# A change to a kernel

A Trainium2 kernel in raw Bass. Each change is traced through the code before it is run; then its result is given, and at the end why.

## The inputs

From the reference program:

~~~python
D_MODEL = 1024
BATCH = 1
SEQ = 256
DEPTH = 2
HEAD_DIM = 64
ATT_HEADS = D_MODEL // HEAD_DIM
ATT_WIDTH = ATT_HEADS * HEAD_DIM
ROT_DIM = HEAD_DIM // 4
ROPE_THETA = 500000.0
DILATED_PATTERNS = ((128, 1), (512, 4), (2048, 16))
MAX_REACH = 2048
Q_BLOCK = 128
SSM_WIDTH = D_MODEL // 2
SSM_GROUP = 16
SSM_GROUPS = SSM_WIDTH // SSM_GROUP
SSM_STATE = 64
POOL_WIDTH = 2 * D_MODEL
POOL_WINDOWS = (2, 4, 8, 16)
POOL_GROUP = POOL_WIDTH // len(POOL_WINDOWS)
EVEN_IN = 4 * ATT_WIDTH + 2 * SSM_WIDTH
EVEN_OUT = ATT_WIDTH + SSM_WIDTH
ODD_IN = 2 * POOL_WIDTH
N_EVEN = (DEPTH + 1) // 2
N_ODD = DEPTH // 2
RMS_EPS = 1e-6
RET_HEAD_DIM = 128
RET_WIDTH = D_MODEL // 2
RET_HEADS = RET_WIDTH // RET_HEAD_DIM
HGRN_HEAD_DIM = 128
HGRN_WIDTH = D_MODEL - RET_WIDTH
HGRN_HEADS = HGRN_WIDTH // HGRN_HEAD_DIM
MIX_WIDTH = RET_WIDTH + HGRN_WIDTH
IN_WIDTHS = [RET_WIDTH] * 4 + [HGRN_WIDTH] * 5
IN_COLS = sum(IN_WIDTHS)
RET_CHUNK = 128
HGRN_CHUNK = 64
ROPE_BASE = 10000.0
def setup_inputs(seed=0):
    out = dict(first_inputs(seed))
    for name, value in second_inputs(seed + 1).items():
        if name != "x":
            out[name + "_2"] = value
    return out
def setup_inputs(seed=0):
    import zlib
    import numpy as np
    out = dict(_drawn_inputs(seed))
    spreads = {}
    factors = {'ssm_a_re': 8.0,
     'ssm_glu_b': 5.917,
     'norm1_g_2': 2.822,
     'ret_norm_g_2': 6.363,
     'hgrn_norm_g_2': 6.573,
     'lower_bounds_2': 8.0,
     'norm2_g_2': 4.292,
     'final_norm_g_2': 2.832}
    for name, (base, spread) in spreads.items():
        noise = np.random.default_rng([zlib.crc32(name.encode()), seed]).standard_normal(out[name].shape)
        drawn = base * np.exp(spread * noise) if base else spread * noise
        out[name] = __import__('jax').numpy.asarray(drawn.astype(out[name].dtype))
    for name, factor in factors.items():
        out[name] = (out[name] * factor).astype(out[name].dtype)
    return out
~~~

## The kernel

This version passes the check below. Parts that the changes do not touch are left out, as marked.

~~~python
from contextlib import ExitStack
import math
import numpy as np
import concourse.bass as bass
from concourse import mybir
F32 = mybir.dt.float32
F32R = mybir.dt.float32r
U8 = mybir.dt.uint8
ALU = mybir.AluOpType
ACT = mybir.ActivationFunctionType
X = mybir.AxisListType.X
P = 128
S = 256
# ... lines 14 to 48 left out
for _name, _n in [("ident", P), ("attmask", 3 * P), ("rope_c", NT * 8), ("rope_s", NT * 8), ("block_start", SB), ("not_first", SB), ("none", 3 * 32),
# ... lines 50 to 52 left out
NCON = _at
def constants():
    con = np.zeros((P, NCON), np.float32)
    put = lambda name, a: con.__setitem__((slice(None), slice(*CON[name])), np.asarray(a, np.float32).reshape(P, -1))
    put("ident", np.eye(P))
# ... lines 58 to 78 left out
    pool = np.zeros((P, 4, 3 * P), np.float32)
# ... lines 80 to 88 left out
    masks = np.zeros((P, LEVELS, P), np.float32)
# ... lines 90 to 93 left out
    return con, pool.reshape(P, -1), decay.reshape(P, -1), masks.reshape(P, -1)
# ... lines 95 to 109 left out
def build(nc, a, out):
    with ExitStack() as ctx:
# ... lines 112 to 115 left out
        WORK = 17920
        BOARD = WORK + DC * S
        shared = [("ring", [P, RING, SLOT]), ("xs", [P, NT, D]), ("board", [P, BOARD])]
        with ExitStack() as names:
            ring, xs, board = [names.enter_context(nc.sbuf_tensor(n, shape, F32)) for n, shape in shared]
        ring_r, xs_r, board_r = [sb(n + "_parts", shape, F32R) for n, shape in shared]
        work, work_r = board[:, 0:WORK], board_r[:, 0:WORK]
# ... lines 123 to 126 left out
        con = sb("con", [P, NCON])
# ... lines 128 to 135 left out
        def cn(name):
            lo, hi = CON[name]
            return con[:, lo:hi]
        ident = cn("ident")
# ... lines 140 to 179 left out
        escT = area(15104, "p (h k n) -> p h k n", h=2, k=3, n=P)
        scale = area(15872, "p (h i n) -> p h i n", h=2, i=NT, n=P)
        nmax = area(16384, "p (h i) -> p h i", h=HEADS, i=NT)
        esum = area(16416, "p (h i) -> p h i", h=HEADS, i=NT)
        erec = area(16448, "p (h i) -> p h i", h=HEADS, i=NT)
        attT = xs[:].rearrange("p i (c s) -> p (i c) s", s=S)
        x0_hi = ring_r[:, RING - 1, 0:2048].rearrange("p (c s) -> p c s", c=DC)
        x0_lo = ring_r[:, RING - 1, 2048:4096].rearrange("p (c i s) -> p c i s", c=DC, i=NT)
        yg_hi = work_r[:, 0:1024].rearrange("p (c s) -> p c s", c=4)
        yg_lo = work_r[:, 16896:17920].rearrange("p (c i s) -> p c i s", c=4, i=NT)
        m0_hi = work_r[:, 0:2048].rearrange("p (c s) -> p c s", c=DC)
        m0_lo = work_r[:, 6144:8192].rearrange("p (c s) -> p c s", c=DC)
        gs_hi = work_r[:, 8192:9216].rearrange("p (c s) -> p c s", c=4)
        gs_lo = work_r[:, 9216:10240].rearrange("p (c s) -> p c s", c=4)
        u_tok = area(0, "p (i n) -> p i n", i=NT, n=POOL_W)
        gT = area(4096, "p (c s) -> p c s", c=16, s=S)
        poolm = area(12288, "p (w n) -> p w n", w=4, n=3 * P)
        part = lambda at: work_r[:, at:at + 4096].rearrange("p (c s) -> p c s", c=16)
        mix_hi, mix_lo = part(8192), part(13824)
        g_hi, g_lo = part(0), part(4096)
        x_lo = xs_r[:].rearrange("p i (c s) -> p c i s", c=DC)
        rq_tok = area(0, "p (i n) -> p i n", i=NT, n=512)
        rk_tok = area(1024, "p (i n) -> p i n", i=NT, n=512)
        rv_tok = area(2048, "p (i n) -> p i n", i=NT, n=512)
        v2_tok = area(3072, "p (i n) -> p i n", i=NT, n=512)
        rgT = area(4096, "p (h s) -> p h s", h=RH, s=S)
        hgT = area(16384, "p (h s) -> p h s", h=RH, s=S)
        x_lo2 = work_r[:, 4096:6144].rearrange("p (c i s) -> p c i s", c=DC, i=NT)
        Q2_AT, K2_AT = 6144, 8192
        q2 = area(Q2_AT, "p (d n) -> p d n", d=2, n=RH * S)
        k2 = area(K2_AT, "p (d h s) -> p d h s", d=2, h=RH, s=S)
        qs = area(10240, "p (h s) -> p h s", h=RH, s=S)
        pairs = area(11264, "p (j h t) -> p j h t", j=NT, h=RH, t=P)
        cross = area(12288, "p (j h t) -> p j h t", j=NT, h=RH, t=P)
        DEC_AT = [13312, 15360, 16384, 16896, 17152, 17280, 17344]
        decays = area(13312, "p (d h s) -> p d h s", d=2, h=RH, s=S)
        kdiag = xs[:, 0, :].rearrange("p (h s) -> p h s", h=RH)
        kmix = [xs[:, 0, :], xs[:, 1, :]]
        decay = area(Q2_AT, "p (h i n) -> p h i n", h=RH, i=NT, n=S)
        rqT = area(K2_AT, "p (h s) -> p h s", h=RH, s=S)
        rkT = area(K2_AT + 1024, "p (h s) -> p h s", h=RH, s=S)
        rsc = [area(10240 + 512 * b, "p (i n) -> p i n", i=NT, n=S) for b in range(2)]
        mix = xs
        mT = area(0, "p (c s) -> p c s", c=8, s=S)
        m_hi = work_r[:, 2048:4096].rearrange("p (c s) -> p c s", c=8)
        m_lo = work_r[:, 0:2048].rearrange("p (c s) -> p c s", c=8)
        at = [0]
        def next_area(pattern, **sizes):
            here = at[0]
            n = 1
            for v in sizes.values():
                n *= v
            at[0] += n
            assert at[0] <= EXTRA_AT
            return area(here, pattern, **sizes)
        xeT = next_area("p (k c) -> p k c", k=DC, c=CAP)
        xe = next_area("p (b m) -> p b m", b=2, m=P)
        wsel = next_area("p (i q c) -> p i q c", i=NT, q=4, c=CAP)
        csel = next_area("p (i c) -> p i c", i=NT, c=CAP)
        wselT = next_area("p (i s) -> p i s", i=NT, s=P)
        sgate = next_area("p (n) -> p n", n=256)
        hid = next_area("p (m b) -> p m b", m=P, b=2)
        hidT = next_area("p (b c) -> p b c", b=2, c=P)
        ye = next_area("p (n) -> p n", n=256)
        affT = next_area("p (s) -> p s", s=S)[0:NE]
        selT = next_area("p (s) -> p s", s=S)[0:NE]
        rankT = next_area("p (s) -> p s", s=S)[0:NE]
        top8 = next_area("p (n) -> p n", n=8)[0:NE]
        affe = next_area("p (i e) -> p i e", i=NT, e=NE)
        aff = next_area("p (i e) -> p i e", i=NT, e=NE)
        slot = next_area("p (i e) -> p i e", i=NT, e=NE)
        zeros = work_r[:, 3200:3200 + P]
        stat = sb("stat", [P, 8, 8])
        ones = sb("ones", [P, 1])
        lbt = sb("lbt", [P, 3, RH])
        wr = sb("wr", [P, 2, DC, NE])
        masks = sb("masks", [P, LEVELS, P], U8)
        raw_masks = q_tok[:, 0, :]
        units = []
        def by_columns(w, rows, lo, n):
            return w[0:rows, lo:lo + n].rearrange("(k p) n -> p k n", p=P), rows // P, n
        def by_rows(w, k0, nk):
            return w[k0 * P:(k0 + nk) * P, :].rearrange("(k p) n -> p k n", p=P), nk, w.shape[1]
        wi = a["even_w_in"][0]
        for lo in (4096, 0, 512, 1024, 1536, 2048, 2560, 4608, None, 3072, 3584):
            units.append(by_columns(a["ssm_glu_w"][0], SSM_W, 0, 512) if lo is None else by_columns(wi, D, lo, 512))
        for k0 in (8, 0, 4):
            units.append(by_rows(a["even_w_out"][0], k0, 4))
        for n in range(8):
            units.append(by_columns(a["odd_w_in"][0], D, 512 * n, 512))
        for g in range(4):
            units.append(by_columns(a["pool_w"][0][g], 512, 0, 512))
        for k in range(4):
            units.append(by_rows(a["odd_w_out"][0], 4 * k, 4))
        FIRST2, OUT2, MOE = [], [], []
        for l in range(2):
            FIRST2.append(len(units))
            for lo in (0, 2048, 2560, 3072, 3584, 512, 1024, 4096, 1536):
                units.append(by_columns(a["w_in_2"][l], D, lo, 512))
            OUT2.append(len(units))
            for k in (1, 0):
                units.append(by_rows(a["w_out_2"][l], 4 * k, 4))
            MOE.append(len(units))
            units += [None] * (6 * NE)
        landed = [sem(f"landed{i}") for i in range(RING + EXTRA)]
        unit_done = sem("unit_done")
        WHOLE = (FIRST2[1],)
        SPLIT = [u for u in range(3, len(units)) if units[u] and u not in WHOLE]
        LAST_X = 10
        user, place, high_place, slot_no, count_in, loads = [], [], [], [], [], [0] * (RING + EXTRA)
        extras = []
        for u in range(len(units)):
            extra = [EXTRA_OF[(u - m) % WHEEL] for m in MOE if 0 <= u - m < 6 * NE and (u - m) % WHEEL in EXTRA_OF]
            two = u in SPLIT and 2 * units[u][1] * units[u][2] > SLOT
            extras.append(extra)
            place.append(None if extra else len(user))
            high_place.append(None if extra else place[u] + two)
            user += [] if extra else [u] * (1 + two)
        SWITCH = place[LAST_X + 1]
        def ring_slot(t):
            turn = (t - SWITCH) % RING
            return t % (RING - 1) if t < SWITCH else RING - 1 if turn == RING - 1 else (SWITCH + turn) % (RING - 1)
        for u in range(len(units)):
            slot_no.append(RING + extras[u][0] if extras[u] else ring_slot(place[u]))
            loads[slot_no[u]] += 1
            count_in.append(loads[slot_no[u]])
        POOL_HIGH = [11, 12, 13]
        SCALAR_HIGH = [u for u in SPLIT if u not in POOL_HIGH]
        QUARTERED = [FIRST2[l] + n for l in range(2) for n in (6, 7)]
        def vector_lows(u):
            return sum(4 if v in QUARTERED else 1 for v in SPLIT if v <= u)
        def free_at(t):
            if t < SWITCH + RING - 1:
                return user[t - (RING - 1)] + 1 if t >= RING - 1 else None
            return LAST_X + 1 if t == SWITCH + RING - 1 else user[t - RING] + 1
        def slot_of(u, parts=None):
            _, k, n = units[u]
            of = lambda mem, t, at=0: mem[:, ring_slot(t), at:at + k * n].rearrange("p (k n) -> p k n", k=k)
            if not parts:
                return of(ring, place[u])
            return of(ring_r, high_place[u], SLOT // 2 if high_place[u] == place[u] else 0), of(ring_r, place[u])
        def slot_mem(s):
            return ring[:, s, :] if s < RING else board[:, EXTRA_AT + (s - RING) * SLOT:EXTRA_AT + (s - RING + 1) * SLOT]
# ... lines 323 to 340 left out
        act_own, dve_own, pool_own = sem("act_own"), sem("dve_own"), sem("pool_own")
# ... lines 342 to 423 left out
        zero_set = sem("zero_set")
        csel_sb = sem("csel_sb")
        wsel_sb = sem("wsel_sb")
        gt_ps = sem("gt_ps")
        ge_ps = sem("ge_ps")
# ... lines 429 to 447 left out
        def _(sp):
# ... lines 449 to 451 left out
            sp.dma_start(con[:], a["constants"]).then_inc(small_in, 16)
# ... lines 453 to 503 left out
        def _(gp):
# ... lines 505 to 514 left out
            for w, t in enumerate((q_tok, k_tok)):
                gp.wait_ge(dense_out, 3 + 2 * w)
                hv = t.rearrange("p i (h c) -> p i h c", c=HD)
                for i in range(NT):
# ... lines 519 to 526 left out
                    g.tensor_tensor(x1, t4[0], t4[1], ALU.subtract).then_inc(rope_done, 1)
# ... lines 528 to 536 left out
            g.tensor_tensor(gs_lo, gsT, gs_hi.bitcast(F32), ALU.subtract).then_inc(gs_lo_done, 1)
# ... lines 538 to 545 left out
            for l in range(2):
                for w, t in enumerate((rq_tok, rk_tok)):
                    gp.wait_ge(dense_out, 26 + 11 * l + (1, 8)[w])
                    hv = t.rearrange("p i (h c) -> p i h c", c=RD)
                    for i in range(NT):
# ... lines 551 to 558 left out
                        g.tensor_tensor(x1, t4[0], t4[1], ALU.subtract).then_inc(rot_done, 1)
# ... lines 560 to 563 left out
                with gp.Fori(0, NE) as e:
                    gp.wait_ge(csel_sb, e + (NE * l + 1))
                    gp.wait_ge(gt_ps, e + ((NE + 1) * l + 1))
# ... lines 567 to 573 left out
        def _(act):
# ... lines 575 to 745 left out
            for l in range(2):
# ... lines 747 to 827 left out
                with act.Fori(0, NE) as e:
                    act.wait_ge(unit_done, e * 6 + (MOE[l] + 4))
                    s.activation(sgate, WB[0][:, 0:256], ACT.Silu).then_inc(sg_sb, 1)
                    act.wait_ge(gt_ps, e + ((NE + 1) * l + 2))
# ... lines 832 to 839 left out
        def _(dve):
# ... lines 841 to 854 left out
            def gain_out(i, name, low=None):
# ... lines 856 to 866 left out
                for half in range(2 if low is not None else 0):
# ... lines 868 to 870 left out
                    tt(low[:, c, i, :], xs[:].rearrange("p i (c s) -> p c i s", c=DC)[:, c, i, :],
                       xT_r[:, c, i * P:(i + 1) * P].bitcast(F32), ALU.subtract).then_inc(xT_ready, 1)
# ... lines 873 to 893 left out
            own.link(tt(sm(3), vc("log_dt"), sm(2), ALU.subtract))
# ... lines 895 to 908 left out
            own.link(tt(sm(8), sm(8), sm(10), ALU.subtract))
            tt(sm(9), sm(0), sm(11), ALU.subtract).then_inc(tiny_v, 1)
# ... lines 911 to 915 left out
            own.link(tt(sm(6), sm(4), sm(6), ALU.subtract))
# ... lines 917 to 929 left out
            for i in reversed(range(SL)):
                times(z, sm(3), sm(4))
                z = pair(B_AT + 32 * i)
                own.go(tt(z[:, 0], by_re[:, 0], by_im[:, 1], ALU.subtract))
# ... lines 934 to 947 left out
            own.link(tt(sm(13), sm(13), sm(14), ALU.subtract))
# ... lines 949 to 953 left out
            own.go(tt(z[:, 0], by_re[:, 0], by_im[:, 1], ALU.subtract))
            own.link(stt(z[:, 1], by_im[:, 0], -1.0, by_re[:, 1], ALU.mult, ALU.subtract))
            for d in range(1, SL):
# ... lines 957 to 959 left out
                own.link(tt(z[:, 1], by_re[:, 1], by_im[:, 0], ALU.subtract))
# ... lines 961 to 970 left out
            tt(cs[:, 1, :], cs[:, 1, :], nearest[1], ALU.subtract).then_inc(frac_ready, 1)
            own.settle()
            tt(cs[:, 0, :], cs[:, 0, :], nearest[0], ALU.subtract).then_inc(frac_ready, 1)
# ... lines 974 to 977 left out
            def states(c):
# ... lines 979 to 992 left out
                own.link(tt(by_cos[:, 1, :], st[:, 1, :], by_sin[:, 0, :], ALU.subtract))
# ... lines 994 to 999 left out
                tt(st[:, 0, :], by_cos[:, 0, :], by_sin[:, 1, :], ALU.subtract).then_inc(state_ready, 1)
                tt(st[:, 1, :], by_cos[:, 1, :], by_sin[:, 0, :], ALU.add).then_inc(state_ready, 1)
                dve.wait_ge(state_ready, 2 * c + 2)
            def low_part(u, quarter=None):
# ... lines 1004 to 1008 left out
                if quarter is None:
                    tt(lo, slot_of(u), hi.bitcast(F32), ALU.subtract).then_inc(lo_done, 1)
                    return
                k = slice(units[u][1] * quarter // 4, units[u][1] * (quarter + 1) // 4)
                tt(lo[:, k], slot_of(u)[:, k], hi[:, k].bitcast(F32), ALU.subtract).then_inc(lo_done, 1)
            own.settle()
            dve.wait_ge(x_hi_done, 1)
            tt(x0_lo, xT[:].rearrange("p c (i s) -> p c i s", i=NT),
               x0_hi.bitcast(F32).rearrange("p c (i s) -> p c i s", i=NT), ALU.subtract).then_inc(x_lo_done, 1)
            low_part(3)
            dve.wait_ge(skip_in, 16 * SL)
            for t in range(SSM_TILES):
                dve.wait_ge(within_ps, t // 4 + 1)
                stt(within[t], ident, skip[:, 4 * (t % 4) + t // 4:4 * (t % 4) + t // 4 + 1], WB[2 + t // 4 % 2][:, P * (t % 4):P * (t % 4) + P], ALU.mult,
# ... lines 1023 to 1032 left out
            tt(yg_lo, yg.rearrange("p c (i s) -> p c i s", i=NT), yg_hi.bitcast(F32).rearrange("p c (i s) -> p c i s", i=NT),
               ALU.subtract).then_inc(yg_lo_done, 1)
            low_part(9)
            am = cn("attmask")
            def gated_heads(b):
# ... lines 1038 to 1042 left out
                tt(m0_lo[:, both, :], attT[:, both, :], m0_hi[:, both, :].bitcast(F32), ALU.subtract).then_inc(at_sb, 1)
            between = {2: lambda: low_part(10), 4: lambda: low_part(11), 6: lambda: low_part(12), 7: lambda: low_part(13)}
            for n in range(HEADS // 2 + 1):
# ... lines 1046 to 1063 left out
                if n < HEADS // 2:
                    dve.wait_ge(sc_exp, 4 * n + 4)
                    own.link(v.reciprocal(erec[:, 2 * n:2 * n + 2, :], esum[:, 2 * n:2 * n + 2, :]))
                    tt(scale.rearrange("p h i n -> p (h i) n"), ident.unsqueeze(1).to_broadcast([P, 4, P]),
# ... lines 1068 to 1085 left out
            for g in range(4):
                low_part(16 + g)
                for b in range(2):
# ... lines 1089 to 1091 left out
                    tt(mix_lo[:, c, :], WB[n % 4][:].rearrange("p (c s) -> p c s", c=2), mix_hi[:, c, :].bitcast(F32),
                       ALU.subtract).then_inc(mix_lo_done, 1)
            for g in range(4):
                low_part(20 + g)
            for g, more in enumerate(((24, 25), (), (26,), ())):
# ... lines 1097 to 1105 left out
                tt(g_lo[:, c, :], gT[:, c, :], g_hi[:, c, :].bitcast(F32), ALU.subtract).then_inc(g_lo_done, 1)
# ... lines 1107 to 1109 left out
            tt(lbt[:, 0, :], vc("lb1"), vc("lb0"), ALU.subtract).then_inc(lb_diff, 1)
            v.memset(ones[:], 1.0).then_inc(zero_set, 1)
            for l in range(2):
# ... lines 1113 to 1137 left out
                def operands(n):
                    half = 1 << (n - 2)
                    nb = RH * S // (2 * half)
                    M, D0 = 2 * nb, DEC_AT[n - 2]
                    both = [[RH * S + half, 2], [2 * half, nb], [1, half]]
                    return (view(Q2_AT, both), view(D0 + 1, [[M - 1, 2], [2, nb], [0, half]]),
                            view(K2_AT, both), view(D0 + M + 1, [[-(M + 1), 2], [2, nb], [0, half]]))
                def lengthen_keys(n):
                    if n <= LEVELS:
                        _, _, kv, by = operands(n)
                        dve.wait_ge(km_ready, (LEVELS - 1) * l + n - 1)
                        own.settle()
                        tt(kv, kv, by, ALU.mult).then_inc(lv_ready, 1)
                lengthen_keys(2)
                low_part(u + 5)
                dve.wait_ge(lv_plain, LP * l + 2)
                for n in range(2, LEVELS + 1):
                    dve.wait_ge(lv_ps, 9 * l + n)
                    dve.wait_ge(lv_ready, LV * l + 2 * n)
                    qv, by, _, _ = operands(n)
                    tt(qv, qv, by, ALU.mult).then_inc(lv_ready, 1)
                    if n < LEVELS:
                        D0, D1, m = DEC_AT[n - 2], DEC_AT[n - 1], 2 * (RH * S >> (n - 1))
                        own.go(tt(view(D1, [[1, 2 * m // 2]]), view(D0, [[2, m]]), view(D0 + 1, [[2, m]]), ALU.mult))
                    if n - 1 in PICKED:
                        dve.wait_ge(lv_sb, 2 * (len(PICKED) * l + n - 2))
                        pick(n - 1)
                    lengthen_keys(n + 1)
                    if n <= 5:
                        low_part(u + 6, n - 2)
                    else:
                        low_part(u + 7, n - 6)
                low_part(u + 7, 3)
                low_part(u + 8)
                dve.wait_ge(head_std, 2 * l + 1)
                own.link(v.reciprocal(stat[:, 4, 0:2], stat[:, 1, 0:2]))
                for j in range(NT):
                    ts(mix[:, j, 512:1024], WB[2 + j][:], stat[:, 4, j:j + 1], RD ** -0.5, ALU.mult,
                       ALU.mult).then_inc(mix_tok, 1)
                dve.wait_ge(decay_in, 16 * (l + 1))
                for h in range(RH):
                    dve.wait_ge(rs_ps, RH * l + h + 1)
                    if h >= 2:
                        dve.wait_ge(rp_ps, RH * l + h - 1)
                    tt(rsc[h % 2], WB[h % 2][:].rearrange("p (i n) -> p i n", i=NT), decay[:, h], ALU.mult).then_inc(rs_sb, 1)
                low_part(u + 9)
                def merge(k):
                    gain, gate = ((f"ret_{l}", rgT), (f"hgrn_{l}", hgT))[k]
                    for b in range(2):
                        dve.wait_ge(gm_ps, 4 * l + 2 * (1 - k) + b + 1)
                        both = slice(4 * k + 2 * b, 4 * k + 2 * b + 2)
                        for c in range(2):
                            own.go(stt(mT[:, 4 * k + 2 * b + c, :], WB[2 * (1 - k) + b][:, c * S:(c + 1) * S],
                                       vc(gain, 2 * b + c), gate[:, 2 * b + c, :], ALU.mult, ALU.mult))
                        own.settle()
                        own.link(v.tensor_copy(m_hi[:, both, :], mT[:, both, :]))
                        tt(m_lo[:, both, :], mT[:, both, :], m_hi[:, both, :].bitcast(F32), ALU.subtract).then_inc(gm_sb, 1)
                dve.wait_ge(dense_out, DO + 10)
                merge(1)
                low_part(u + 10)
                dve.wait_ge(head_std, 2 * l + 2)
                own.link(v.reciprocal(stat[:, 3, :], stat[:, 3, :]))
                for j in range(NT):
                    tt(mix[:, j, 0:512].rearrange("p (h n) -> p h n", h=RH), WB[2 + j][:].rearrange("p (h n) -> p h n", h=RH),
                       stat[:, 3, 4 * j:4 * j + 4].unsqueeze(2).to_broadcast([P, RH, P]), ALU.mult).then_inc(mix_tok, 1)
                dve.wait_ge(dense_out, DO + 11)
                merge(0)
                def add_half(i, b):
                    half = slice(512 * b, 512 * b + 512)
                    tt(x[:, i, half], x[:, i, half], DP[i][:, b, :], ALU.add).then_inc((x_half, x_ready)[b], 1)
                dve.wait_ge(tile0_ps, 3 + l)
                tt(zeros, ident, ident, ALU.subtract).then_inc(zero_set, 1)
                add_half(0, 0)
                add_half(0, 1)
                dve.wait_ge(half_ps, 6 + 2 * l)
                add_half(1, 0)
                gain_out(0, f"n2_{l}")
                normalise(0)
                dve.wait_ge(unit_done, MOE[l])
                add_half(1, 1)
                gain_out(1, f"n2_{l}")
                inverse(1)
                dve.wait_ge(lg_ps, l + 1)
                own.link(v.tensor_reduce(stat[:, 4, 0:2], WB[0][:, 0:NT * NE].rearrange("p (i e) -> p i e", i=NT), X, ALU.max))
                stt(stat[:, 5, 0:2], stat[:, 4, 0:2], -1.0, rstd[:], ALU.mult, ALU.mult).then_inc(lg_max, 1)
                dve.wait_ge(lg_exp, 2 * (l + 1))
                own.link(v.reciprocal(stat[:, 6, 2:4], stat[:, 6, 0:2]))
                tt(aff, affe, stat[:, 6, 2:4].unsqueeze(2).to_broadcast([P, NT, NE]), ALU.mult).then_inc(aff_sb, 1)
                ts(xs[:, 1, :], x[:, 1, :], rstd[:, 1:2], None, ALU.mult).then_inc(xs_ready, 2)
                dve.wait_ge(aff_ps, l + 1)
                seen = WB[1][0:NE, 0:S]
                for _ in range(CAP // 8):
                    own.link(v.max(top8, seen))
                    own.link(v.match_replace(out=affT, in_to_replace=top8, in_values=seen, imm_value=-1.0))
                    seen = affT
                own.link(ts(selT, affT, 0.0, None, ALU.is_lt))
                own.link(v.tensor_tensor_scan(rankT, ones[0:NE].to_broadcast([NE, S]), selT, 0.0, ALU.mult, ALU.add))
                tt(rankT, rankT, selT, ALU.mult).then_inc(slot_sb, 1)
                dve.wait_ge(slot_ps, l + 1)
                slot_in = WB[2][:, 0:NT * NE].rearrange("p (i e) -> p i e", i=NT)
                tt(csel, slot_in[:, :, 0:1].to_broadcast([P, NT, CAP]), cn("slots").unsqueeze(1).to_broadcast([P, NT, CAP]),
                   ALU.is_equal).then_inc(csel_sb, 1)
                v.tensor_copy(slot, slot_in).then_inc(sel_ready, 1)
                g2 = vc(f"n2p_{l}").unsqueeze(2).to_broadcast([P, DC, CAP])
                def chosen_rows(e):
                    dve.wait_ge(ge_ps, e + ((NE + 1) * l + 2))
                    v.tensor_copy(xe.rearrange("p b m -> p (b m)"), WB[3][:, 256:512]).then_inc(ge_sb, 1)
                def expert_input(e):
                    dve.wait_ge(xe_ps, e + (NE * l + 1))
                    tt(xeT.rearrange("p (q b) c -> p b q c", b=2), WB[1][:, 0:256].rearrange("p (b q c) -> p b q c", b=2, q=4),
                       g2.rearrange("p (q b) c -> p b q c", b=2), ALU.mult).then_inc(xe_sb, 1)
                def hidden(e):
                    dve.wait_ge(sg_sb, e + (NE * l + 1))
                    tt(hid.rearrange("p m b -> p (m b)"), sgate, WB[0][:, 256:512], ALU.mult).then_inc(hid_sb, 1)
                def expert_out(e):
                    dve.wait_ge(unit_done, e * 6 + (MOE[l] + 6))
                    v.tensor_copy(ye, WB[3][:, 0:256]).then_inc(ye_sb, 1)
                def choose(e):
                    dve.wait_ge(wsel_sb, e * 2 + 2 * NE * l)
                    tt(csel, slot[:, :, bass.ds(e, 1)].to_broadcast([P, NT, CAP]),
                       cn("slots").unsqueeze(1).to_broadcast([P, NT, CAP]), ALU.is_equal).then_inc(csel_sb, 1)
                dve.wait_ge(sel_ready, l + 1)
                chosen_rows(0)
                expert_input(0)
                choose(1)
                with dve.Fori(0, NE - 2) as e:
                    hidden(e)
                    chosen_rows(e + 1)
                    expert_out(e)
                    expert_input(e + 1)
                    choose(e + 2)
                hidden(NE - 2)
                chosen_rows(NE - 1)
                expert_out(NE - 2)
                expert_input(NE - 1)
                hidden(NE - 1)
                expert_out(NE - 1)
                dve.wait_ge(sc_y, NE * (l + 1))
                for i in range(NT):
                    for b in range(2):
                        tt(x[:, i, 512 * b:512 * b + 512].rearrange("p (r n) -> p r n", r=2),
                           x[:, i, 512 * b:512 * b + 512].rearrange("p (r n) -> p r n", r=2),
                           DP[b][:, :, 256 * i:256 * i + 256], ALU.add).then_inc(x_ready, 1)
                if l == 0:
                    rows_of = lambda c, i: xs[:].rearrange("p i (c s) -> p c i s", c=DC)[:, c, i, :]
                    for i in range(NT):
                        dve.wait_ge(x_ready, 8 + 2 * i)
                        normalise(i)
# ... lines 1286 to 1292 left out
                    for i in range(NT):
                        for half in range(2):
# ... lines 1295 to 1297 left out
                            tt(x_lo2[:, c, i, :], rows_of(c, i), hi.bitcast(F32), ALU.subtract).then_inc(xT_ready, 1)
# ... lines 1299 to 1305 left out
        def _(pe):
            mm, tr = nc.tensor.matmul, nc.tensor.transpose
# ... lines 1308 to 1316 left out
            def products(o, x_parts, y_parts, start, stop):
                mm(o, x_parts[0], y_parts[0], start=start, stop=False)
                mm(o, x_parts[0], y_parts[1], start=False, stop=False)
                return mm(o, x_parts[1], y_parts[0], start=False, stop=stop)
            def token_unit(u, act_T, d, slots=()):
# ... lines 1322 to 1324 left out
                for i in range(NT):
                    for k in range(nk):
# ... lines 1327 to 1331 left out
                        else:
                            last = mm(d[:, i, :], act_T[:, k, i, :], w[:, k, :], start=k == 0, stop=k == nk - 1)
                last.then_inc(unit_done, 1)
            def t_unit(u, act_T, d, slots=()):
# ... lines 1336 to 1338 left out
                for c in range(4):
                    ahead(slots, c)
                    for k in range(nk):
# ... lines 1342 to 1347 left out
                        last = mm(d[:, c // 2, (c % 2) * S:(c % 2 + 1) * S], w[:, k, c * P:(c + 1) * P],
                                  act_T[:, k, :], start=k == 0, stop=k == nk - 1)
                last.then_inc(unit_done, 1)
            def rows_unit(u, act_T, first, last_unit, slots=(), late=()):
                w = slot_of(u, u in SPLIT)
                arrived(u)
                for i in range(NT):
                    for n in range(2):
                        ahead(slots, 2 * i + n)
                        for k in range(4):
# ... lines 1358 to 1364 left out
                            last = mm(DP[i][:, n, :], act_T[k][:, i * P:(i + 1) * P], w[:, k, 512 * n:512 * n + 512],
# ... lines 1366 to 1374 left out
            def transpose_rows(rows, i):
                for half in range(2):
# ... lines 1377 to 1379 left out
                    for c in range(4):
                        last = tr(WB[2 * i + half][:, c * P:(c + 1) * P],
                                  rows[:, i, (4 * half + c) * P:(4 * half + c + 1) * P], ident)
# ... lines 1383 to 1392 left out
            def b_transposes(_):
                pe.wait_ge(bmat_in, 16)
                for c in range(4):
                    for f in range(2):
                        last = tr(WB[c // 2][:].rearrange("p (c j f m) -> p c f j m", c=2, j=4, f=2)[:, c % 2, f], b_rows[:, c, f, :],
                                  ident)
                last.then_inc(bmat_ps, 1)
            def blocks(_):
                pe.wait_ge(dense_out, 1)
                pe.wait_ge(bmat_sb, 2)
                for c in range(4):
                    for i in range(SL):
                        for j in range(4):
                            r = slice(32 * j, 32 * j + 32)
                            last = mm(WB[j][32 * i:32 * i + 32, SB * c:SB * c + SB], ident[r, r],
                                      u_steps[r, c, i, :], start=True, stop=True)
                last.then_inc(u_ps, 1)
            def bpow_transposes(k):
# ... lines 1411 to 1415 left out
                for f in range(2):
                    for t in range(2):
                        last = tr(WB[2 + k % 2][:, (2 * f + t) * P:(2 * f + t + 1) * P], bpow[f][:, 2 * k + t, :], ident)
                last.then_inc(bt_ps, 1)
            def within_blocks(c):
# ... lines 1421 to 1426 left out
                for t in tiles_of(c):
                    o = WB[2 + c % 2][:, P * (t % 4):P * (t % 4) + P]
                    for i in range(1, SL):
                        mm(o[32 * i:32 * i + 32, 0:32 * i], bmat[:, t, 0, :], cn("none")[:, 0:32 * i], start=True, stop=True)
                    for f in range(2):
                        for i in range(SL):
                            last = mm(o[32 * i:32 * i + 32, 32 * i:P], bmat[:, t, f, :], cpow[f][:, t, 0:P - 32 * i],
                                      start=f == 0, stop=f == 1, skip_group_check=True)
                last.then_inc(within_ps, 1)
            def drives(c):
# ... lines 1437 to 1440 left out
                for f in range(2):
                    for t in tiles_of(c):
                        last = mm(WB[c % 2][:, (4 * f + t % 4) * SB:(4 * f + t % 4 + 1) * SB], bpow[f][:, t, :],
                                  u_blocks[:, t, :], start=True, stop=True)
                last.then_inc(drive_ps, 1)
            def outputs(c):
# ... lines 1447 to 1452 left out
                for t in tiles_of(c):
                    o, at = WB[2 + c % 2][:, SB * (t % 4):SB * (t % 4) + SB], SB * (t % 4)
                    mm(o, within[t], u_blocks[:, t, :], start=True, stop=False, skip_group_check=True)
                    for f in range(2):
                        last = mm(o[:, 1:SB], cpow[f][:, t, :], state[c % 2][:, f, at:at + SB - 1], start=False, stop=f == 1,
                                  skip_group_check=True)
                last.then_inc(y_ps, 1)
            def by_token(_):
                pe.wait_ge(yb_sb, 4)
                pe.wait_ge(drive_used, 4)
                for c in range(4):
                    for j in range(4):
                        for i in range(SL):
                            t, r = 4 * c + j, slice(32 * i, 32 * i + 32)
                            last = mm(WB[i][32 * j:32 * j + 32, SB * c:SB * c + SB], ident[r, r], y_blocks[r, t, :],
# ... lines 1468 to 1470 left out
            def qk_transposes(b):
# ... lines 1472 to 1477 left out
                for c in range(2):
                    for i in range(NT):
                        ch = 2 * (b % 4) + c
                        last = tr(WB[b % 4][:, (2 * c + i) * P:(2 * c + i + 1) * P], src[:, i, ch * P:(ch + 1) * P], ident)
                last.then_inc(qk_ps, 1)
            def scores(n):
# ... lines 1484 to 1487 left out
                for q, cols, keys in ((slice(0, P), slice(0, P), slice(0, P)), (slice(P, S), slice(P, 3 * P), slice(0, S))):
                    for h in range(2):
                        r = slice(64 * h, 64 * h + 64)
                        last = mm(WB[h][:, cols], qT[r, n, q], kT[r, n, keys], start=True, stop=True)
                last.then_inc(sc_ps, 1)
            def turned(n):
# ... lines 1494 to 1497 left out
                for h in range(2):
                    for k in range(3):
                        last = mm(WB[2 + h][:, k * P:(k + 1) * P], esc[:, h, k, :], scale[:, h, (k + 1) // 2, :], start=True,
                                  stop=True)
                last.then_inc(et_ps, 1)
            def values(n):
                pe.wait_ge(et_sb, 2 * n + 2)
                for i, j, k, start, stop in ((0, 0, 0, True, True), (1, 0, 1, True, False), (1, 1, 2, False, True)):
                    for h in range(2):
                        r, at = slice(64 * h, 64 * h + 64), (2 * n + h) * HD
                        last = mm(WB[2 + i][r, 3 * P:4 * P], v_tok[:, j, at:at + HD], escT[:, h, k, :], start=start, stop=stop,
# ... lines 1509 to 1545 left out
            def pooled(g):
                pe.wait_ge(dense_out, 16 + g + 1)
                for b in range(2):
# ... lines 1549 to 1551 left out
                    for c in range(2):
                        ch = 4 * g + 2 * b + c
                        o = WB[n % 4][:, c * S:(c + 1) * S]
                        mm(o, u_tok[:, 0, ch * P:(ch + 1) * P], poolm[:, g, 0:S], start=True, stop=False)
                        last = mm(o[:, P:S], u_tok[:, 1, ch * P:(ch + 1) * P], poolm[:, g, S:3 * P], start=False,
# ... lines 1557 to 1581 left out
            for l in range(2):
# ... lines 1583 to 1588 left out
                def level(n):
# ... lines 1590 to 1596 left out
                    for tl in range(NT):
                        for h in range(RH):
# ... lines 1599 to 1611 left out
                            last = mm(o, x_, y_, start=True, stop=True)
                    last.then_inc(lv_ps, 1)
                def hgrn_out():
                    pe.wait_ge(lv_plain, LP * (l + 1))
                    for j in range(NT):
                        for h in range(RH):
                            o, c = WB[2 + j][:, h * P:(h + 1) * P], slice(h * P, (h + 1) * P)
                            mm(o, pairs[:, j, h, :], v2_tok[:, j, c], start=True, stop=False)
                            last = mm(o, cross[:, 1 - j, h, :], v2_tok[:, 1 - j, c], start=False, stop=True)
                    last.then_inc(ho_ps, 1)
                def ret_transposes(w):
# ... lines 1623 to 1625 left out
                    for h in range(RH):
                        for i in range(NT):
                            c = (h % 2) * S + i * P
                            last = tr(WB[h // 2][:, c:c + P], (rq_tok, rk_tok)[w][:, i, h * P:(h + 1) * P], ident)
                    last.then_inc(rt_ps, 1)
                def ret_scores(h):
# ... lines 1632 to 1635 left out
                    for i in range(NT):
                        last = mm(WB[h % 2][:, i * S:(i + 1) * S], rkT[:, h, i * P:(i + 1) * P], rqT[:, h, :],
                                  start=True, stop=True)
                    last.then_inc(rs_ps, 1)
                def ret_out(h):
                    if h == 0:
                        pe.wait_ge(mix_tok, 4 * l + 2)
                        pe.wait_ge(dense_out, DO + 9)
                    pe.wait_ge(rs_sb, RH * l + h + 1)
                    for j in range(NT):
                        for i in range(NT):
                            last = mm(WB[2 + j][:, h * P:(h + 1) * P], rsc[h % 2][:, i, j * P:(j + 1) * P],
                                      rv_tok[:, i, h * P:(h + 1) * P], start=i == 0, stop=i == 1)
                    last.then_inc(rp_ps, 1)
                def mix_transposes(k):
                    if k == 0:
                        pe.wait_ge(mix_tok, 4 * (l + 1))
                    for b in range(2):
                        for c in range(2):
                            for i in range(NT):
                                ch = 4 * k + 2 * b + c
                                last = tr(WB[2 * (1 - k) + b][:, (2 * c + i) * P:(2 * c + i + 1) * P],
                                          mix[:, i, ch * P:(ch + 1) * P], ident)
                        last.then_inc(gm_ps, 1)
                def rows_half(i, half):
                    pe.wait_ge((x_half, x_ready)[half], ((1 + 2 * l, 5 + 6 * l)[half]) + i)
                    for c in range(4):
                        last = tr(WB[2 * i + half][:, c * P:(c + 1) * P], x[:, i, (4 * half + c) * P:(4 * half + c + 1) * P], ident)
                    last.then_inc(xt_ps, 1)
                def first_rows():
                    for half in range(2):
                        rows_half(0, half)
                def logits(i, half):
                    count["xT"] += 1
                    pe.wait_ge(xT_ready, count["xT"])
                    for k in range(4 * half, 4 * half + 4):
                        last = mm(WB[0][:, NE * i:NE * i + NE], xT[:, k, i * P:(i + 1) * P], wr[:, l, k, :], start=k == 0,
                                  stop=k == DC - 1)
                    return last
                def first_logits():
                    for half in range(2):
                        logits(0, half)
                    rows_half(1, 0)
                read_out = (1, 2, 4, 6, 7, 8, 9, 10, 11)
                ahead_of = {4: [[], [], [at(level, 0)], [at(level, 1)]],
                            5: [[at(level, 2)], [at(level, 3)], [at(level, 4)], [at(level, 5)]],
                            6: [[at(level, 6)], [at(level, 7)], [at(level, 8)], [hgrn_out]],
                            7: [[at(ret_transposes, 0)], [at(ret_transposes, 1)], [at(ret_scores, 0)], [at(ret_scores, 1)]],
                            8: [[at(ret_out, 0), at(ret_scores, 2)], [at(ret_out, 1), at(ret_scores, 3)],
                                [at(ret_out, 2)], [at(ret_out, 3), at(mix_transposes, 1)]]}
                ahead_of[0] = [[], [at(transpose_x, 1)], [full_rows if l else tile_in_xT], []]
                for n in range(9):
                    if n == 1 and l == 0:
                        pe.wait_ge(dense_out, DO)
                    if n == 1 and l == 1:
                        tile_in_xT()
                        tile_in_xT()
                    if n >= 2:
                        pe.wait_ge(dense_out, DO + read_out[n - 2])
                    if u + n in WHOLE:
                        token_unit(u + n, xs[:].rearrange("p i (c s) -> p c i s", c=DC), DP[n % 2], ahead_of.get(n, ()))
                        continue
                    (token_unit if n in (0, 4, 5, 6) else t_unit)(u + n, (xT_r, x_lo2), DP[n % 2], ahead_of.get(n, ()))
                pe.wait_ge(dense_out, DO + 11)
                pe.wait_ge(router_in, 32)
                for n in range(2):
                    pe.wait_ge(gm_sb, 4 * l + 2 * (n + 1))
                    chunks = range(4 - 4 * n, 8 - 4 * n)
                    rows_unit(OUT2[l] + n, [[t[:, c, :] for c in chunks] for t in (m_hi, m_lo)], n == 0, n == 1,
                              [[], [], [at(mix_transposes, 0)], []] if n == 0 else [[], [], [], [first_rows]],
                              [[], [], [], [first_logits]] if n else ())
                rows_half(1, 1)
                logits(1, 0)
# ... lines 1709 to 1722 stand in the diff
                last.then_inc(slot_ps, 1)
                count["xs"] += 2 * NT
                def gather(e):
                    if isinstance(e, int) and e == 0:
                        pe.wait_ge(xs_ready, count["xs"])
                    pe.wait_ge(csel_sb, e + (NE * l + 1))
                    for i in range(NT):
                        for q in range(4):
                            last = mm(WB[3][32 * q:32 * q + 32, 256:512].rearrange("p (b m) -> p b m", b=2), csel[:, i, :],
                                      xs[:, i, :].rearrange("p (m q b) -> p q b m", q=4, b=2)[:, q], start=i == 0,
                                      stop=i == 1, skip_group_check=True)
                    last.then_inc(ge_ps, 1)
                def gathered(e):
                    pe.wait_ge(ge_sb, e + (NE * l + 1))
                    for b in range(2):
                        last = tr(WB[1][:, b * P:(b + 1) * P], xe[:, b, :], ident)
                    last.then_inc(xe_ps, 1)
                def expert(e, j0, turn=None, more=True):
                    one = e + (NE * l + 1)
                    def in_place(j):
                        s = slot_no[MOE[l] + j0 + j]
                        had = 16 * count_in[MOE[l] + j0 + j]
                        pe.wait_ge(landed[s], had if turn is None else turn * (16 * (6 * TURN_E // WHEEL)) + had)
                        return slot_mem(s)
                    pe.wait_ge(xe_sb, one)
                    for j in range(4):
                        w = in_place(j)
                        for k in range(4):
                            for q in range(4):
                                last = mm(WB[0][32 * q:32 * q + 32, 256 * (j % 2):256 * (j % 2) + 256],
                                          xeT[:, 4 * (j // 2) + k, :], w[:, k * D + 256 * q:k * D + 256 * q + 256],
                                          start=j == 0 and k == 0, stop=j >= 2 and k == 3, skip_group_check=True)
                        last.then_inc(unit_done, 1)
                    if more:
                        gather(e + 1)
                    pe.wait_ge(wsel_sb, e * 2 + (2 * NE * l + 2))
                    for i in range(NT):
                        last = tr(WB[1][:, 256 + i * P:256 + (i + 1) * P], wsel[:, i].rearrange("p q c -> p (q c)"), ident)
                    last.then_inc(gt_ps, 1)
                    pe.wait_ge(hid_sb, one)
                    for b in range(2):
                        last = tr(WB[2][:, b * P:(b + 1) * P], hid[:, :, b], ident)
                    last.then_inc(ht_ps, 1)
                    pe.wait_ge(ht_sb, one)
                    if more:
                        pe.wait_ge(ge_sb, one + 1)
                    for j in range(2):
                        w = in_place(4 + j)
                        for qq in range(2):
                            for b in range(2):
                                q = 2 * j + qq
                                for r in range(4):
                                    at = qq * 2 * FF + b * FF + 256 * r
                                    last = mm(WB[3][32 * r:32 * r + 32, 0:256], hidT[:, b, 32 * q:32 * q + 32],
                                              w[:, at:at + 256], start=q == 0 and b == 0, stop=q == 3 and b == 1,
                                              skip_group_check=True)
                        last.then_inc(unit_done, 1)
                    pe.wait_ge(gt_sb, one)
                    if more:
                        gathered(e + 1)
                    pe.wait_ge(ye_sb, one)
                    for i in range(NT):
                        for r in range(4):
                            rows = slice(32 * r, 32 * r + 32)
                            last = mm(yb[r][:, 256 * i:256 * i + 256], wselT[rows, i, :], ye[rows, :], start=False,
                                      stop=False, skip_group_check=True)
                    last.then_inc(sc_y, 1)
                gather(0)
# ... lines 1791 to 1798 left out
def layout(inputs):
# ... lines 1800 to 1816 left out
    b = np.zeros((4, 4, 2, SSM_H, 2, 2, SSM_N), np.float32)
    c = np.zeros((2, SSM_N, 2, SSM_TILES, 2, SSM_H), np.float32)
# ... lines 1819 to 1840 left out
~~~

## The check

Each version is built for the chip and then run in the instruction-level simulator with its race detector on. The run must end, and the outputs must be finite and agree with the reference within bounds. A version can fail by a data race, a semaphore race, a deadlock, NaN or inf, wrong values, a read of memory that it has not written, or a refusal by the build. The simulator fills memory that was never written with NaN and refuses most reads of bytes that still belong to an earlier tile. The race detector takes semaphore waits and drains, with what follows from them, as order. Queue order serves between TensorE's matmuls and transposes, except in the row-tile case below; on another engine it does not order a compute instruction's write after an earlier compute instruction's read, whatever the distance. It also counts as data races, when nothing orders them, two engines on one PSUM bank and 32-partition quadrant, reads included; two matmuls from different row tiles of one tiling mode into one bank and quadrant; and two Pool instructions in which different Q7 cores both read or both write the same 16 partitions, the cores being counted from each operand's start partition. A wait on an engine's compute instruction covers its earlier compute instructions. Most reads of SBUF or PSUM bytes last written under another tensor's name are refused, padding included.

## Change 1, to the kernel above

~~~diff
--- before.py
+++ after.py
@@ -1709,14 +1709,17 @@
                 logits(1, 1).then_inc(lg_ps, 1)
                 pe.wait_ge(zero_set, l + 2)
                 yb = [DP[r // 2][:, r % 2, :] for r in range(4)]
-                for r in range(4):
-                    last = mm(yb[r], zeros, m_hi[:, 0:2, :].rearrange("p c s -> p (c s)"), start=True, stop=True)
-                    if r >= 2:
-                        last.then_inc((ge_ps, gt_ps)[r - 2], 1)
+                def zero(rounds):
+                    for _ in range(rounds):
+                        for r in range(4):
+                            last = mm(yb[r], zeros, m_hi[:, 0:2, :].rearrange("p c s -> p (c s)"), start=True, stop=True)
+                    return last
+                zero(2).then_inc(ge_ps, 1)
                 pe.wait_ge(aff_sb, l + 1)
                 for i in range(NT):
                     last = tr(WB[1][0:NE, i * P:(i + 1) * P], aff[:, i, :], ident)
                 last.then_inc(aff_ps, 1)
+                zero(5).then_inc(gt_ps, 1)
                 pe.wait_ge(slot_sb, l + 1)
                 for i in range(NT):
                     last = tr(WB[2][:, NE * i:NE * i + NE], rankT[:, i * P:(i + 1) * P], ident[0:NE, 0:NE])
~~~

### Trace

1. The diff has one hunk, in the TensorE stream inside the layer loop.
 - The loop of four zeroing matmuls over `yb[r]`, with `ge_ps` incremented at r=2 and `gt_ps` at r=3, goes away.
 - `zero(rounds)` is added: `rounds` passes over the four `yb[r]` (DP[0] and DP[1], two 512-column banks each), reading `zeros` and `m_hi[:, 0:2, :]`.
 - `zero(2)` increments `ge_ps` once, before `pe.wait_ge(aff_sb, l + 1)`.
 - `zero(5)` increments `gt_ps` once, after the `aff_ps` transposes and before `pe.wait_ge(slot_sb, l + 1)`.

2. Counts. Before, each layer gave `ge_ps` one extra and `gt_ps` one extra. After, the same: one from `zero(2)`, one from `zero(5)`. With 'gather' and 'expert' giving NE each, every layer adds NE+1. The readers `ge_ps, e + ((NE + 1) * l + 2)` at e=0, l=0 ask for 2: zeroing plus gather(0). At l=1 they ask NE+3: NE+1 from layer 0, one zeroing, one gather. The readers of `gt_ps` at `(NE + 1) * l + 1` (Pool) and `+ 2` (Activation) fit as well.

3. Does `gt_ps` moving later create a cycle? Pool waits `csel_sb` and then `gt_ps >= (NE+1)*l+1`. `csel_sb` for e=0 comes from the Vector line after `dve.wait_ge(slot_ps, l + 1)`, and `slot_ps` is issued by TensorE after `zero(5)`. So Pool's wait is met before its `csel_sb` one could be. `zero(5)` itself waits for nothing new. No cycle arises from it.

4. Are `zeros` still zero during `zero(5)`? `zeros = work_r[:, 3200:3328]`, inside board columns 0 to WORK. The next areas allocated from column 0 are xeT (DC*CAP), xe 256, wsel, csel and so on. After `zero_set`, Vector writes `aff` (waiting lg_exp), `xs`, then waits `aff_ps` before `affT`, `selT`, `rankT`, `top8`. Activation writes `affe` after `lg_ps`. With `zero(2)` placed before `aff_sb`, it had those same neighbours; `zero(5)` now follows `aff_ps`, so Vector's writes to affT, top8, selT and rankT run beside it.

5. Addresses, with NT=2, DC=8, S=256. CAP appears in `wsel.rearrange("p q c -> p (q c)")` transposed to 128 rows, so 4*CAP=128 and CAP=32. xeT 0–256; xe 256–512; wsel 2*4*32=256, to 768; csel 64, to 832; wselT 256, to 1088; sgate to 1344; hid to 1600; hidT to 1856; ye to 2112; affT to 2368; selT to 2624; rankT to 2880; top8 to 2888; then affe, aff, slot at NT*NE each. `slot_ps`, NE: transposes `WB[2][:, NE*i:NE*i+NE]`, NE at most 128. For NE=16, affe 2888–2920, aff to 2952, slot to 2984. `zeros` at 3200 is clear of them when 6*NE <= 312.

6. Does `m_hi[:, 0:2, :]` = work columns 2048–2560 survive? It covers ye's end (2048–2112), affT (2112–2368) and selT (2368–2560 of 2624). Vector's `v.match_replace(out=affT, ...)` follows `dve.wait_ge(aff_ps, l + 1)`. The increment of `aff_ps` sits on the transposes before `zero(5)`. `zero(5)` is 20 matmuls reading `m_hi` columns 2048–2560, after that increment. Does anything make Vector wait for them? Vector's next TensorE wait is `slot_ps`, after the writes to affT, selT and rankT. So the reads by `zero(5)` and the writes to affT and selT are unordered.

7. In the earlier code the zeroing came ahead of the `aff_ps` transposes; a wait on an engine's compute instruction covers its earlier compute ones, so `aff_ps` covered those reads. Only `zero(2)` keeps that cover. Partition overlap: affT is sliced `[0:NE]`, and `m_hi` is read on all 128 partitions, so rows 0 to NE-1 overlap. The values would be multiplied by zero and stay finite, yet the access conflict stands.

8. Timing: each pass moves 4 matmuls of 512 columns, so `zero(5)` spans several microseconds, while Vector starts `v.max`, then `match_replace`, straight after `aff_ps`. Overlap is real.

9. PSUM: `DP` banks are last read by Vector's `add_half(1, 1)`, before `xT_ready` which logits await; first writing is as before. `seen = WB[1]` read by Vector is another bank. Operand types are those of the former matmul. start=True repeats overwrite with zero, so the later scatter accumulates onto zero.

10. Weighing: semaphore counts and values hold. The certain fault is `zero(5)` reading `m_hi` columns 2112–2560 while Vector writes `affT` and `selT`, with no wait between. The forecast is a data race in SBUF, in layer 0.

Verdict before the run: it fails with a data race (chance of passing: 4 in 100).

### Result

The version failed with a data race.

~~~text
RaceCondition: Single-core race (core 0)
WRITE(board) without proper synchronization with prior op READ(board_parts) which is PE instruction #3317, but this WRITE is only synchronized with PE instructions through #3314.
Prior Instruction I-6391 :  PE Matmult out=[dt.float32@dense1_set:[[1024, 128], [1, 512]]] in=[dt.float32r@board_parts_set+2048:[[19968, 128], [1, 512]], dt.float32r@board_parts_set+3200:[[19968, 128], [1, 128]]] start_tensor_calc=True stop_tensor_calc=True tile_size=(128, 128) tile_position=(0, 0) 
Current Instruction I-2411 : DVE MatchReplace wait:S[dve_own]>=155 out=[dt.float32@board_set+2112:[[19968, 16], [1, 256]]] in=[dt.float32@board_set+2880:[[19968, 16], [1, 8]], dt.float32@bank1_set:[[512, 16], [1, 256]]] imm_value=-1.0  update:S[dve_own]++1
~~~

## Trying a fix

Step 6 found it: `MatchReplace` writes affT at +2112 ordered only through PE #3314, the `aff_ps` transpose, while matmul #3317 of `zero(5)` reads `m_hi` from +2048. The moving operand needs finite `board_parts` columns outside every expert area; `m_hi[:, 4:6, :]`, columns 3072–3584, supplies them.

~~~diff
--- before.py
+++ after.py
@@ -1713,5 +1713,5 @@
                     for _ in range(rounds):
                         for r in range(4):
-                            last = mm(yb[r], zeros, m_hi[:, 0:2, :].rearrange("p c s -> p (c s)"), start=True, stop=True)
+                            last = mm(yb[r], zeros, m_hi[:, 4:6, :].rearrange("p c s -> p (c s)"), start=True, stop=True)
                     return last
                 zero(2).then_inc(ge_ps, 1)
~~~

The `next_area` tiles end at 2984, so Vector's writes to affT, selT, rankT and top8 miss columns 3072–3584. `merge(1)` filled them through `board_parts`, and `zeros` inside them is finite. The risk is a weight load: `EXTRA_AT` is not printed, but four slots of 4096 ending at BOARD 19968 would start it exactly at 3584. Counts and operand shapes stay the same. A pass is likely. Chance of passing: 88 in 100.

The patched version passed the check.

The run confirms that the moved read is free of races in the simulator; the patched version was not run on a chip. The patch cures the fault without added order, and all seven zeroing passes stay where the change put them. The start of the weight slots at 3584 was a guess at left-out lines. The pass shows no conflict there but does not prove that number.

## Why change 1 failed

The check's own rule decides: a wait on an engine's compute instruction covers its earlier compute instructions, not its later ones. Before the change all four zeroing matmuls preceded the transposes, so `aff_ps` protected their reads.

By the code, a chip's results would likely stand: the racing bytes are finite and are multiplied by zeros, so `yb` still receives zero. That was not run on a chip.

The trace in hindsight. The forecast of a data race in SBUF was right; the message does not name the layer. Steps 6 and 7 decided it, and they hold. The message also confirms step 5's layout, with `affT` on 16 partitions and `top8` at 2880, which settles its conditional on NE: `slot` ends at 2984, below `zeros` at 3200. The `selT` write that steps 6 and 10 name is a second unordered pair by the same code, though only the `affT` pair was reported; the patched version removes both.

To carry over. When instructions move past the one that carries a semaphore increment, list every operand they read or write, including one that is only multiplied by zero. Then check whether an engine released by that increment overwrites what they read, or touches what they write, before it meets a wait that covers them.
